# A change to a kernel

A Trainium2 kernel in Tile. Each change is traced through the code before it is run; then its result is given, and at the end why.

## The inputs

From the reference program:

~~~python
D_MODEL = 1024
BATCH = 1
SEQ = 512
DEPTH = 4
CHUNK = 64
N_MIXERS = 3
N_GLA = (DEPTH + 2) // 3
N_MLA = (DEPTH + 1) // 3
N_CONV = DEPTH // 3
ALPHA = (2 * DEPTH) ** 0.25
BETA = (8 * DEPTH) ** -0.25
LN_EPS = 1e-5
RMS_EPS = 1e-6
PLE_DIM = 256
D_FF = 4 * D_MODEL
MAX_OFFSET = 4096
GLA_HEADS = 4
GLA_DK = D_MODEL // 2 // GLA_HEADS
GLA_DV = D_MODEL // GLA_HEADS
GLA_GATE_RANK = 16
GLA_TAU = 16.0
GLA_HK = GLA_HEADS * GLA_DK
GLA_HV = GLA_HEADS * GLA_DV
GLA_SPLITS = [GLA_HK, 2 * GLA_HK, 2 * GLA_HK + GLA_HV, 2 * GLA_HK + GLA_HV + D_MODEL]
GLA_IN = 2 * GLA_HK + GLA_HV + D_MODEL + GLA_GATE_RANK
MLA_HEADS = 8
MLA_NOPE = 128
MLA_ROPE = 64
MLA_V = 128
MLA_Q_RANK = 256
MLA_KV_RANK = 256
MLA_IN = MLA_Q_RANK + MLA_KV_RANK + MLA_ROPE
ROPE_BASE = 10000.0
Q_BLOCK = 128
CONV_WIDTH = 3
kernel_name = 'hybrid_gla_mla_shortconv_deepnorm_trunk'
~~~

The reference program's inputs, by name, type and shape:

~~~text
x: float32 [1, 512, 1024]
p: float32 [4, 1, 512, 256]
positions: int32 [1, 512]
gla_w_in: float32 [2, 1024, 3088]
gla_w_gate_up: float32 [2, 16, 512]
gla_b_gate: float32 [2, 512]
gla_norm_g: float32 [2, 256]
gla_w_out: float32 [2, 1024, 1024]
mla_w_in: float32 [1, 1024, 576]
mla_q_norm: float32 [1, 256]
mla_kv_norm: float32 [1, 256]
mla_w_uq: float32 [1, 256, 1536]
mla_w_ukv: float32 [1, 256, 2048]
mla_w_out: float32 [1, 1024, 1024]
conv_w_in: float32 [1, 1024, 3072]
conv_w: float32 [1, 3, 1024]
conv_w_out: float32 [1, 1024, 1024]
ln_g: float32 [4, 2, 1024]
ln_b: float32 [4, 2, 1024]
mlp_w1: float32 [4, 1024, 4096]
mlp_w2: float32 [4, 4096, 1024]
ple_w_gate: float32 [4, 1024, 1024]
ple_w_proj: float32 [4, 256, 1024]
~~~

## The kernel

This version passes the check below.

~~~python
import math
from contextlib import ExitStack
import numpy as np
import concourse.bass as bass
import concourse.tile as tile
from concourse import mybir
from concourse._compat import with_exitstack
F32 = mybir.dt.float32
F32R = mybir.dt.float32r
I32 = mybir.dt.int32
AF = mybir.ActivationFunctionType
ALU = mybir.AluOpType
AX = mybir.AxisListType
ENG = mybir.EngineType
P = 128
T = 512
NT = T // P
D = 1024
KB = D // P
DEPTH = 4
ALPHA = (2 * DEPTH) ** 0.25
LN_EPS = 1e-5
RMS_EPS = 1e-6
GH = 4
TAU = 16.0
AHEAD = 1
LEVELS = (64, 32, 16, 8, 4, 2, 1)
MH = 8
NEG = -1.0e30
MAGIC = 12582912.0
PIECE = 512
def _pieces(x, bits, n):
    out = []
    for _ in range(n - 1):
        s = 2.0 ** (bits - 1 - math.floor(math.log2(abs(x))))
        c = math.floor(x * s) / s
        out.append(c)
        x -= c
    out.append(float(np.float32(x)))
    return out
@with_exitstack
def trunk(ctx: ExitStack, tc: tile.TileContext, I: dict, out: bass.AP, layers=range(DEPTH)):
    nc = tc.nc
    V, A, G, PE, SP = nc.vector, nc.scalar, nc.gpsimd, nc.tensor, nc.sync
    wraw = ctx.enter_context(tc.tile_pool(name="wraw", bufs=2))
    wspl = ctx.enter_context(tc.tile_pool(name="wspl", bufs=4))
    r8 = ctx.enter_context(tc.tile_pool(name="r8", bufs=10))
    xnp = ctx.enter_context(tc.tile_pool(name="xnp", bufs=4))
    t2 = ctx.enter_context(tc.tile_pool(name="t2", bufs=8))
    gbp = ctx.enter_context(tc.tile_pool(name="gbp", bufs=1))
    cp = ctx.enter_context(tc.tile_pool(name="cp", bufs=1))
    sm = ctx.enter_context(tc.tile_pool(name="sm", bufs=2))
    pp = ctx.enter_context(tc.tile_pool(name="pp", bufs=8, space=bass.MemoryType.PSUM))
    dp = ctx.enter_context(tc.tile_pool(name="dp", bufs=2, space=bass.MemoryType.DRAM))
    ctx.enter_context(tc.manual_schedule(engines={ENG.PE}))
    cnt = [0]
    def nm(s):
        cnt[0] += 1
        return f"{s}_{cnt[0]}"
    def ring(shape, dt=F32):
        return r8.tile(shape, dt, tag="r8", name=nm("r"))
    def tmp(dt=F32, shape=(P, T)):
        return t2.tile(list(shape), dt, tag="t2", name=nm("t"))
    def bank():
        return pp.tile([P, T], F32, tag="ps", name=nm("ps"))
    def small(n, tag, bufs=2):
        return sm.tile([P, n], F32, tag=tag, name=nm(tag), bufs=bufs)
    def f(ap):
        return ap.bitcast(F32)
    def split(h, l, src, pre=None):
        A.copy(h, src)
        return V.tensor_tensor(out=l, in0=src, in1=f(h), op=ALU.subtract)
    def wload(ap, n=2048):
        raw = wraw.tile([P, 2048], F32, tag="raw", name=nm("raw"))
        h = wspl.tile([P, 2048], F32R, tag="wh", name=nm("wh"))
        l = wspl.tile([P, 2048], F32R, tag="wl", name=nm("wl"))
        SP.dma_start(raw[:, :n], ap)
        for c in range(0, n, PIECE):
            split(h[:, c : c + PIECE], l[:, c : c + PIECE], raw[:, c : c + PIECE])
        return h, l
    def v3(pair, c):
        return tuple(t.rearrange("p (k c) -> p k c", c=c) for t in pair)
    def mm3(o, a, b, start, stop):
        (ah, al), (bh, bl) = a, b
        PE.matmul(o, ah, bh, start=start, stop=False)
        PE.matmul(o, ah, bl, start=False, stop=False)
        PE.matmul(o, al, bh, start=False, stop=stop)
    ident = cp.tile([P, P], F32, tag="ident", name="ident")
    masks = cp.tile([P, len(LEVELS) + 1, P], I32, tag="masks", name="masks")
    ones = cp.tile([P, P], F32R, tag="ones", name="ones")
    nhalf = cp.tile([P, 4], F32, tag="nhalf", name="nhalf")
    bgate = cp.tile([P, 2, 4], F32, tag="bgate", name="bgate")
    normg = cp.tile([P, 2, 2], F32, tag="normg", name="normg")
    convw = cp.tile([P, 3, KB], F32, tag="convw", name="convw")
    freq = cp.tile([P, 2], F32, tag="freq", name="freq")
    perm = cp.tile([P, P], F32R, tag="perm", name="perm")
    def load_constants():
        V.memset(nhalf, -0.5)
        V.memset(f(ones), 1.0)
        praw = tmp()[:, :P]
        for t, n in ((bgate, "gla_bg"), (ident, "c_ident"), (masks, "c_masks"), (normg, "gla_ng"), (convw, "conv_w"),
                     (freq, "c_freq"), (praw, "c_perm")):
            SP.dma_start(t, I[n])
        A.copy(perm, praw)
    pend = []
    def flush(n=None):
        k = len(pend) if n is None else min(n, len(pend))
        for _ in range(k):
            pend.pop(0)()
    def rstd_of(dst, src, n, scale, eps):
        V.tensor_scalar(out=dst, in0=src, scalar1=scale, scalar2=eps, op0=ALU.mult, op1=ALU.add)
        G.tensor_tensor(out=dst, in0=dst, in1=nhalf[:, :n], op=ALU.pow)
    def ln_half(z, st, hf):
        V.bn_stats(st[:, 6 * hf : 6 * hf + 6], z[:, hf * 512 : hf * 512 + 512])
    def ln_apply(z, st, gb):
        mv = small(2, "mv")
        V.bn_aggr(mv, st.rearrange("p (a b) -> p a b", b=6))
        rs = small(1, "rs")
        rstd_of(rs, mv[:, 1:2], 1, 1.0, LN_EPS)
        V.scalar_tensor_tensor(out=z, in0=z, scalar=mv[:, 0:1], in1=gb[:, 0, :], op0=ALU.subtract, op1=ALU.mult)
        V.scalar_tensor_tensor(out=z, in0=z, scalar=rs, in1=gb[:, 1, :], op0=ALU.mult, op1=ALU.add)
    def ln_tr(t, z, xh, xl):
        for c in range(2):
            ps = bank().rearrange("p (k q) -> p k q", q=P)
            for k in range(4):
                PE.transpose(ps[:, k, :], z[:, (c * 4 + k) * P : (c * 4 + k + 1) * P], ident)
            sl = slice(t * P, t * P + P)
            split(xh[c][:, :, sl], xl[c][:, :, sl], ps)
    def new_xT():
        xh = [ring([P, 4, T], F32R) for _ in range(2)]
        xl = [ring([P, 4, T], F32R) for _ in range(2)]
        return xh, xl
    def load_gb(i, j):
        gb = gbp.tile([P, 2, D], F32, tag="gb", name=nm("gb"))
        SP.dma_start(gb[:, 0, :], I["ln_g"][2 * i + j : 2 * i + j + 1, :].broadcast_to([P, D]))
        SP.dma_start(gb[:, 1, :], I["ln_b"][2 * i + j : 2 * i + j + 1, :].broadcast_to([P, D]))
        return gb
    def xk(x, k, sl=slice(None)):
        xh, xl = x
        return xh[k // 4][:, k % 4, sl], xl[k // 4][:, k % 4, sl]
    def stat_group(w, cb, x, nk=KB, sl=slice(None), o=None, hooks={}):
        ps = bank() if o is None else o
        for k in range(nk):
            if k in hooks:
                hooks[k]()
            c = slice(cb * P, cb * P + P)
            mm3(ps[:, sl], (w[0][:, k, c], w[1][:, k, c]), xk(x, k, sl), k == 0, k == nk - 1)
        return ps
    def nat_group(lhs, ws, t, hooks={}):
        ps = bank()
        n = len(ws) * 4
        for k in range(n):
            if k in hooks:
                hooks[k]()
            w = ws[k // 4]
            mm3(ps, lhs(k, t), (w[0][:, k % 4, :], w[1][:, k % 4, :]), k == 0, k == n - 1)
        return ps
    def add_norm(lhs, unit, xn, gb, scaled, pre=None):
        sts = [small(12, f"st{t}", 1) for t in range(NT)]
        new = []
        for hf in range(2):
            ws = [v3(wload(unit(hf, c)), 512) for c in range(2)]
            for t in range(NT):
                hk = pre(t) if hf == 0 and pre else {}
                if hf == 1 and t >= 2:
                    new = new or [new_xT()]
                    hk = {5: lambda t=t: ln_tr(t - 2, xn[t - 2], *new[0])}
                ps = nat_group(lhs, ws, t, hk)
                z = xn[t][:, hf * 512 : hf * 512 + 512]
                if scaled:
                    V.scalar_tensor_tensor(out=z, in0=z, scalar=ALPHA, in1=ps, op0=ALU.mult, op1=ALU.add)
                else:
                    V.tensor_tensor(out=z, in0=z, in1=ps, op=ALU.add)
                ln_half(xn[t], sts[t], hf)
                if hf == 1:
                    ln_apply(xn[t], sts[t], gb)
        return new[0]
    def out_proj(i, lhs, wname, j, xn, pre=None):
        return add_norm(lhs, lambda hf, c: I[wname][j, hf, c], xn, load_gb(i, 0), True, pre)
    def mlp(i, x, xn):
        def hidden_out(ps, hh, hl, fb):
            r = tmp()
            A.activation(r, ps, AF.Relu)
            A.activation(r, r, AF.Square)
            split(hh[:, fb, :], hl[:, fb, :], r)
        hid = {}
        def up(g):
            ws = [v3(wload(I["mlp_w1"][i, 2 * g + u]), 256) for u in range(2)]
            hh, hl = ring([P, 4, T], F32R), ring([P, 4, T], F32R)
            hid[g] = (hh, hl)
            if g > 0:
                for fb in range(4):
                    hidden_out(stat_group(ws[fb // 2], fb % 2, x), hh, hl, fb)
                return
            pss = [bank() for _ in range(4)]
            for half in range(2):
                for fb in range(4):
                    hk = {}
                    if half == 0 and fb in (1, 3):
                        hk = {2: lambda t=2 + fb // 2: ln_tr(t, xn[t], *x)}
                    stat_group(ws[fb // 2], fb % 2, x, sl=slice(half * 256, half * 256 + 256), o=pss[fb], hooks=hk)
                    if half == 1:
                        hidden_out(pss[fb], hh, hl, fb)
        def lhs_of(g):
            hs = [hid.pop(2 * g), hid.pop(2 * g + 1)]
            def lhs(k, t):
                s = slice(t * P, t * P + P)
                return tuple(h[:, k % 4, s] for h in hs[k // 4])
            return lhs
        def down(g):
            lhs = lhs_of(g)
            for hf in range(2):
                ws = [v3(wload(I["mlp_w2"][i, hf, 2 * g + c]), 512) for c in range(2)]
                for t in range(NT):
                    ps = nat_group(lhs, ws, t)
                    z = xn[t][:, hf * 512 : hf * 512 + 512]
                    if g == 0:
                        V.scalar_tensor_tensor(out=z, in0=z, scalar=ALPHA, in1=ps, op0=ALU.mult, op1=ALU.add)
                    else:
                        V.tensor_tensor(out=z, in0=z, in1=ps, op=ALU.add)
        up(0)
        up(1)
        for g in range(3):
            up(2 * g + 2)
            down(g)
            up(2 * g + 3)
        return add_norm(lhs_of(3), lambda hf, c: I["mlp_w2"][i, hf, 6 + c], xn, load_gb(i, 1), False)
    def ple(i, x, xn, last):
        pT = v3(wload(I["pT"][i], 1024), 512)
        wp = v3(wload(I["ple_proj"][i]), 1024)
        proj = [ring([P, 4, T]) for _ in range(2)]
        for db in range(KB):
            ps = bank()
            for k in range(2):
                c = slice(db * P, db * P + P)
                mm3(ps, (wp[0][:, k, c], wp[1][:, k, c]), (pT[0][:, k, :], pT[1][:, k, :]), k == 0, k == 1)
            A.copy(proj[db // 4][:, db % 4, :], ps)
            if db == 1:
                ln_tr(2, xn[2], *x)
            if db == 5:
                ln_tr(3, xn[3], *x)
        if not last:
            nh, nl = new_xT()
            xd = dp.tile([T, D], F32, tag="xd", name=nm("xd"))
        else:
            nh = nl = xd = None
        ins = None
        for db in range(KB):
            if db % 2 == 0:
                wg = v3(wload(I["ple_gate"][i, db // 2]), 256)
            xh, xl = xk(x, db)
            xs = tmp()
            V.tensor_tensor(out=xs, in0=f(xh), in1=f(xl), op=ALU.add)
            sg = tmp()
            if last and db == KB - 1:
                ps = bank()
                for q in range(2):
                    sl = slice(256 * q, 256 * q + 256)
                    stat_group(wg, db % 2, x, sl=sl, o=ps)
                for q in range(2):
                    sl = slice(256 * q, 256 * q + 256)
                    A.activation(sg[:, sl], ps[:, sl], AF.Sigmoid)
                    V.tensor_tensor(out=sg[:, sl], in0=sg[:, sl], in1=proj[db // 4][:, db % 4, sl], op=ALU.mult)
                    V.tensor_tensor(out=sg[:, sl], in0=sg[:, sl], in1=xs[:, sl], op=ALU.add)
                    SP.dma_start(out[db * P : db * P + P, sl], sg[:, sl])
                continue
            ps = stat_group(wg, db % 2, x)
            A.activation(sg, ps, AF.Sigmoid)
            V.tensor_tensor(out=sg, in0=sg, in1=proj[db // 4][:, db % 4, :], op=ALU.mult)
            V.tensor_tensor(out=sg, in0=sg, in1=xs, op=ALU.add)
            if last:
                SP.dma_start(out[db * P : db * P + P, :], sg)
                continue
            ins = split(nh[db // 4][:, db % 4, :], nl[db // 4][:, db % 4, :], sg)
            def back(sg=sg, db=db):
                ps = bank().rearrange("p (t q) -> p t q", q=P)
                for t in range(NT):
                    PE.transpose(ps[:, t, :], sg[:, t * P : t * P + P], ident)
                o = tmp()
                o3 = o.rearrange("p (t q) -> p t q", q=P)
                A.copy(o3, ps)
                SP.dma_start(xd.rearrange("(t p) d -> p t d", p=P)[:, :, db * P : db * P + P], o3)
            pend.append(back)
            if len(pend) > 2:
                flush(1)
        return (nh, nl), xd, ins
    def load_xn(xd, after):
        xn = []
        with tc.issue_after(after.ins):
            for t in range(NT):
                z = xnp.tile([P, D], F32, tag="xn", name=nm("xn"))
                A.dma_start(z, xd[t * P : t * P + P, :])
                xn.append(z)
        return xn
    def gla(i, j, x, xd, first=None):
        em, exps = [], []
        k4, q4, T4 = ring([P, GH, T]), ring([P, GH, T]), ring([P, GH, T])
        def load(name, u):
            return v3(wload(I[name][j, u]), 256)
        w = load("gla_k", 0) if first is None else v3(first[:2], 256)
        pss = [bank(), bank()]
        for k in range(KB):
            for h in range(2):
                c = slice(h * P, h * P + P)
                mm3(pss[h], (w[0][:, k, c], w[1][:, k, c]), xk(x, k), k == 0, k == KB - 1)
        for h in range(2):
            A.copy(k4[:, h, :], pss[h])
        if first is None:
            graw = wraw.tile([P, 2048], F32, tag="raw", name=nm("raw"))
            SP.dma_start(graw[:, :1536], I["gla_g"][j])
        else:
            graw = first[2]
        gs = wspl.tile([P, 2048], F32R, tag="wh", name=nm("wh"))
        ul = wspl.tile([P, 2048], F32R, tag="wl", name=nm("wl"))
        r32, s32 = (w[:, :1024].rearrange("p (n c) -> p n c", c=32) for w in (graw, gs))
        A.copy(s32[:, :, 0:16], r32[:, :, 0:16])
        V.tensor_tensor(out=s32[:, :, 16:32], in0=r32[:, :, 16:32], in1=f(s32[:, :, 0:16]), op=ALU.subtract)
        uc = slice(1024, 1536)
        A.copy(gs[0:64, uc], graw[0:64, uc])
        A.copy(ul[64:128, uc], graw[64:128, uc])
        V.tensor_tensor(out=gs[64:128, uc], in0=graw[64:128, uc], in1=f(ul[64:128, uc]), op=ALU.subtract)
        ps = bank()
        g8 = gs[:, :1024].rearrange("p (k c) -> p k c", c=P)
        for k in range(KB):
            xh, xl = xk(x, k)
            PE.matmul(ps, g8[:, k, :], xh, start=k == 0, stop=False)
            PE.matmul(ps, g8[:, k, :], xl, start=False, stop=k == KB - 1)
        gm = tmp(F32R)
        A.copy(gm, ps)
        for r0 in (32, 96):
            rows = slice(r0, r0 + 32)
            V.tensor_tensor(out=gm[rows], in0=ps[rows], in1=f(gm[rows]), op=ALU.subtract)
        flush()
        def gate_logs():
            for hh in range(GH):
                z = bank()
                c = slice(1024 + hh * P, 1024 + hh * P + P)
                PE.matmul(z, gs[:, c], gm, start=True, stop=True)
                b = bgate[:, j, hh : hh + 1]
                e = tmp()
                A.activation(e, z, AF.Abs, bias=b)
                m = tmp()
                V.tensor_scalar(out=m, in0=z, scalar1=b, scalar2=0.0, op0=ALU.add, op1=ALU.min)
                last = A.activation(e, e, AF.Exp, scale=-1.0)
                em.append((e, m))
            with tc.issue_after(last.ins):
                for hh, (e, m) in enumerate(em):
                    last = A.activation(e, e, AF.Ln, bias=1.0)
                    V.tensor_tensor(out=m, in0=m, in1=e, op=ALU.subtract)
                    for t in range(NT):
                        s = slice(t * P, t * P + P)
                        V.tensor_tensor_scan(T4[:, hh, s], f(ones), m[:, s], 0.0, ALU.mult, ALU.add)
            exps.append(last)
        w = load("gla_k", 1)
        if first is not None:
            load_constants()
        for cb in range(2):
            A.copy(k4[:, 2 + cb, :], stat_group(w, cb, x))
            if cb == 0:
                gate_logs()
        Pd = ring([P, GH, NT, P])
        St = [ring([P, 2, 3, 256]) for _ in range(2)]
        def act_exp(o, a):
            with tc.issue_after(exps[0].ins):
                exps.append(A.activation(o, a, AF.Exp, scale=1.0 / TAU))
        def tt(ap, t):
            return ap[:, t * P : t * P + P]
        def bank3():
            return bank().rearrange("p (t q) -> p t q", q=P)
        def single(h, mi, factors):
            e = []
            def prep():
                hl = tmp(F32R), tmp(F32R)
                split(*hl, factors())
                e.extend(hl)
            def mm():
                ps = bank()
                for n, m in enumerate(e):
                    PE.matmul(ps, ones, m, start=n == 0, stop=n == 1)
                keep(h, mi, ps.rearrange("p (t q) -> p t q", q=P))
            return prep, mm
        def keep(h, mi, ps):
            V.copy_predicated(Pd[:, h], masks[:, mi, :].unsqueeze(1).broadcast_to([P, NT, P]), ps)
        def own(h):
            def factors():
                y = tmp()
                V.tensor_tensor(out=y, in0=q4[:, h, :], in1=k4[:, h, :], op=ALU.mult)
                return y
            return single(h, len(LEVELS), factors)
        def neighbour(h):
            def factors():
                e = tmp()[:, : T // 2]
                y = tmp()
                t2v, k2v, y2v = (a.rearrange("p (n c) -> p n c", c=2) for a in (T4[:, h, :], k4[:, h, :], y))
                G.tensor_tensor(out=e, in0=t2v[:, :, 1], in1=t2v[:, :, 0], op=ALU.subtract)
                act_exp(e, e)
                for c in range(2):
                    V.tensor_tensor(out=y2v[:, :, c], in0=k2v[:, :, 1 - c], in1=e, op=ALU.mult)
                V.tensor_tensor(out=y, in0=y, in1=q4[:, h, :], op=ALU.mult)
                return y
            return single(h, len(LEVELS) - 1, factors)
        def level(h, li):
            e = []
            def prep():
                b = LEVELS[li]
                nb = T // (2 * b)
                d = tmp()
                tv = T4[:, h, :].rearrange("p (n c b) -> p n c b", c=2, b=b)
                dv = d.rearrange("p (n c b) -> p n c b", c=2, b=b)
                ref = tv[:, :, 0, b - 1 : b].broadcast_to([P, nb, b])
                G.tensor_tensor(out=dv[:, :, 0, :], in0=ref, in1=tv[:, :, 0, :], op=ALU.subtract)
                G.tensor_tensor(out=dv[:, :, 1, :], in0=tv[:, :, 1, :], in1=ref, op=ALU.subtract)
                act_exp(d, d)
                kE = tmp()
                V.tensor_tensor(out=kE, in0=k4[:, h, :], in1=d, op=ALU.mult)
                qE = tmp()
                (G if li % 2 else V).tensor_tensor(out=qE, in0=q4[:, h, :], in1=d, op=ALU.mult)
                e.extend((kE, qE))
            def mm():
                ps = bank3()
                for t in range(NT):
                    PE.matmul(ps[:, t, :], tt(e[0], t), tt(e[1], t), start=True, stop=True)
                if li:
                    keep(h, li, ps)
                else:
                    A.copy(Pd[:, h], ps)
                    G.memset(Pd[64:128, h, :, 0:64], 0.0)
            return prep, mm
        def inter(h):
            e = {}
            def prep():
                e["g"] = small(3, "gend")
                t3 = T4[:, h, :].rearrange("p (t q) -> p t q", q=P)[:, 0:3, :]
                act_exp(e["g"], t3[:, :, P - 1])
                d = e["d"] = tmp()[:, : 3 * P]
                G.tensor_tensor(out=d.rearrange("p (t q) -> p t q", q=P),
                                in0=t3[:, :, P - 1 : P].broadcast_to([P, 3, P]), in1=t3, op=ALU.subtract)
                act_exp(d, d)
                V.tensor_tensor(out=d, in0=k4[:, h, : 3 * P], in1=d, op=ALU.mult)
            def turn():
                ps = bank()
                for t in range(3):
                    PE.transpose(tt(ps, t), tt(e["d"], t), ident)
                kI = e["k"] = tmp()[:, : 3 * P]
                A.copy(kI, ps[:, : 3 * P])
            def mm():
                st = St[h // 2][:, h % 2]
                for n in range(2):
                    ps = bank()
                    os = [(t, ps[:, t % 2 * 256 : t % 2 * 256 + 256]) for t in range(2 * n, min(2 * n + 2, 3))]
                    for t, o in os:
                        PE.matmul(o, tt(e["k"], t), v[t][:, h * 256 : h * 256 + 256], start=True, stop=True)
                    for t, o in os:
                        if t == 0:
                            A.copy(st[:, 0, :], o)
                        else:
                            V.scalar_tensor_tensor(out=st[:, t, :], in0=st[:, t - 1, :], scalar=e["g"][:, t : t + 1],
                                                   in1=o, op0=ALU.mult, op1=ALU.add)
            return [(prep, turn), (lambda: None, mm)]
        def q_in(h):
            def prep():
                eT = tmp()
                act_exp(eT, T4[:, h, :])
                V.tensor_tensor(out=q4[:, h, :], in0=q4[:, h, :], in1=eT, op=ALU.mult)
            return (lambda: None), prep
        items = []
        for h in range(GH):
            mine = [level(h, li) for li in range(len(LEVELS) - 1)] + [neighbour(h), own(h)]
            more = [(inter(h - 1), (2, 5))] if 0 < h < 3 else [(inter(2), (1, 3)), (inter(3), (4, 6))] if h == 3 else []
            for n, m in enumerate(mine):
                items.append(m)
                items += [it[at.index(n)] for it, at in more if n in at]
            items.append(q_in(h))
        prepped, done, groups = [0], [0], [0]
        def step(last=False):
            groups[0] += 1
            while done[0] < len(items) and (last or done[0] * 17 < groups[0] * len(items)):
                while prepped[0] < min(done[0] + 1 + AHEAD, len(items)):
                    items[prepped[0]][0]()
                    prepped[0] += 1
                items[done[0]][1]()
                done[0] += 1
        for u in range(2):
            w = load("gla_q", u)
            for cb in range(2):
                h = 2 * u + cb
                A.mul(q4[:, h, :], stat_group(w, cb, x), 128.0 ** -0.5)
                if h >= 2:
                    step()
        v = [xnp.tile([P, D], F32, tag="xn", name=nm("v")) for _ in range(NT)]
        for hf in range(2):
            ws = [v3(wload(I["gla_v"][j, hf, c]), 512) for c in range(2)]
            for t in range(NT):
                ps = nat_group(lambda k, t: xk(x, k, slice(t * P, t * P + P)), ws, t)
                vi = A.copy(v[t][:, hf * 512 : hf * 512 + 512], ps)
                step()
        r = [ring([P, 4, T]) for _ in range(2)]
        for u in range(4):
            w = load("gla_r", u)
            for cb in range(2):
                b = 2 * u + cb
                A.copy(r[b // 4][:, b % 4, :], stat_group(w, cb, x))
                step()
        step(True)
        for b in range(KB):
            rb = r[b // 4][:, b % 4, :]
            with tc.issue_after(exps[-1].ins):
                A.activation(rb, rb, AF.Silu)
            V.tensor_scalar(out=rb, in0=rb, scalar1=normg[:, j, b % 2 : b % 2 + 1], scalar2=None, op0=ALU.mult)
        if xd is None:
            xd = I["x"]
        xn = load_xn(xd, vi)
        oT = [None] * NT
        osc = {}
        def pv(t):
            ss = small(4, "ss")
            pss = []
            osc[t] = [tmp(), tmp()]
            for hp in range(2):
                ps = bank()
                pss.append(ps)
                for hh in range(2):
                    h = 2 * hp + hh
                    o = ps[:, hh * 256 : hh * 256 + 256]
                    if t:
                        PE.matmul(o, q4[:, h, t * P : t * P + P], St[hp][:, hh, t - 1, :], start=True, stop=False)
                    PE.matmul(o, Pd[:, h, t, :], v[t][:, h * 256 : h * 256 + 256], start=t == 0, stop=True)
                for hh in range(2):
                    h = 2 * hp + hh
                    o = ps[:, hh * 256 : hh * 256 + 256]
                    c = slice(hh * 256, hh * 256 + 256)
                    A.activation(osc[t][hp][:, c], o, AF.Square, accum_out=ss[:, h : h + 1])
            rs = small(4, "rs4")
            rstd_of(rs, ss, 4, 1.0 / 256, RMS_EPS)
            for hp in range(2):
                o = osc[t][hp]
                for hh in range(2):
                    h = 2 * hp + hh
                    c = slice(hh * 256, hh * 256 + 256)
                    V.tensor_scalar(out=o[:, c], in0=pss[hp][:, c], scalar1=rs[:, h : h + 1], scalar2=None, op0=ALU.mult)
        def gate(t):
            oT[t] = ring([P, 2, KB, P], F32R)
            for c in range(2):
                ps = bank().rearrange("p (k q) -> p k q", q=P)
                for k in range(4):
                    PE.transpose(ps[:, k, :], osc[t][c][:, k * P : k * P + P], ident)
                y = tmp()
                y3 = y.rearrange("p (k q) -> p k q", q=P)
                V.tensor_tensor(out=y3, in0=ps, in1=r[c][:, :, t * P : t * P + P], op=ALU.mult)
                split(oT[t][:, 0, c * 4 : c * 4 + 4, :], oT[t][:, 1, c * 4 : c * 4 + 4, :], y3)
        def pre(t):
            if t == 0:
                pv(0)
                pv(1)
                pv(2)
                gate(0)
                pv(3)
                gate(1)
                return {4: lambda: gate(2)}
            return {4: lambda: gate(3)} if t == 1 else {}
        return out_proj(i, lambda k, t: (oT[t][:, 0, k, :], oT[t][:, 1, k, :]), "gla_out", j, xn, pre), xn
    def mla(i, x, xd, dep):
        gq = gbp.tile([P, 2, D], F32, tag="gb", name=nm("gq"))
        gain = gq[:, 0, 0:512]
        SP.dma_start(gq[:, 0, 0:512], I["mla_gain"][0:1, :].broadcast_to([P, 512]))
        posi = gq[:, 0, 512:1024].bitcast(I32)
        SP.dma_start(posi, I["pos"].broadcast_to([P, T]))
        misc = ring([P, 2, T])
        COS, SIN = misc[:, 0, :], misc[:, 1, :]
        ws = [v3(wload(I["mla_c"][c]), 512) for c in range(2)]
        cn = []
        cT = (ring([P, 4, T], F32R), ring([P, 4, T], F32R))
        def c_tr(t):
            ps = bank().rearrange("p (k q) -> p k q", q=P)
            for k in range(4):
                PE.transpose(ps[:, k, :], cn[t][:, k * P : k * P + P], ident)
            sl = slice(t * P, t * P + P)
            split(cT[0][:, :, sl], cT[1][:, :, sl], ps)
        for t in range(NT):
            hk = {6: lambda t=t: c_tr(t - 1)} if t else {5: flush}
            ps = nat_group(lambda k, t: xk(x, k, slice(t * P, t * P + P)), ws, t, hk)
            ss = small(2, "ss2")
            o = tmp()
            for c in range(2):
                cc = slice(c * 256, c * 256 + 256)
                sq = A.activation(o[:, cc], ps[:, cc], AF.Square, accum_out=ss[:, c : c + 1])
            rs = small(2, "rs2")
            rstd_of(rs, ss, 2, 1.0 / 256, RMS_EPS)
            for c in range(2):
                cc = slice(c * 256, c * 256 + 256)
                V.scalar_tensor_tensor(out=o[:, cc], in0=ps[:, cc], scalar=rs[:, c : c + 1], in1=gain[:, cc],
                                       op0=ALU.mult, op1=ALU.mult)
            cn.append(o)
        wk = v3(wload(I["mla_kr"], 1024), 128)
        ps_kr = stat_group(wk, 0, x, hooks={6: lambda: c_tr(3)})
        with tc.issue_after(dep.ins):
            V.tensor_copy(SIN, posi)
            V.tensor_scalar(out=SIN, in0=SIN, scalar1=freq[:, 0:1], scalar2=None, op0=ALU.mult)
            V.tensor_scalar(out=COS, in0=SIN, scalar1=1.0 / (2 * math.pi), scalar2=MAGIC, op0=ALU.mult, op1=ALU.add)
            V.tensor_scalar(out=COS, in0=COS, scalar1=MAGIC, scalar2=None, op0=ALU.subtract)
            for c in _pieces(2 * math.pi, 8, 4):
                V.scalar_tensor_tensor(out=SIN, in0=COS, scalar=-c, in1=SIN, op0=ALU.mult, op1=ALU.add)
            tp = float(np.float32(2 * math.pi))
            pi = float(np.nextafter(np.float32(math.pi), np.float32(0)))
            V.tensor_scalar(out=COS, in0=SIN, scalar1=pi, scalar2=-tp, op0=ALU.is_gt, op1=ALU.mult)
            V.tensor_tensor(out=SIN, in0=SIN, in1=COS, op=ALU.add)
            V.tensor_scalar(out=COS, in0=SIN, scalar1=-pi, scalar2=tp, op0=ALU.is_lt, op1=ALU.mult)
            V.tensor_tensor(out=SIN, in0=SIN, in1=COS, op=ALU.add)
            V.tensor_scalar(out=SIN, in0=SIN, scalar1=pi, scalar2=-pi, op0=ALU.min, op1=ALU.max)
            V.scalar_tensor_tensor(out=COS, in0=SIN, scalar=-1.0, in1=SIN, op0=ALU.mult, op1=ALU.max)
            V.tensor_scalar(out=COS, in0=COS, scalar1=-1.0, scalar2=math.pi / 2, op0=ALU.mult, op1=ALU.add)
            with tc.issue_after(sq.ins):
                A.activation(COS, COS, AF.Sin)
                A.activation(SIN, SIN, AF.Sin)
            V.tensor_scalar(out=SIN, in0=SIN, scalar1=freq[:, 1:2], scalar2=None, op0=ALU.mult)
        def rope(put, ps, scale):
            h, l, y = tmp(F32R), tmp(F32R), tmp()
            A.mul(h, ps, scale)
            V.scalar_tensor_tensor(out=l, in0=ps, scalar=scale, in1=f(h), op0=ALU.mult, op1=ALU.subtract)
            V.scalar_tensor_tensor(out=y, in0=ps, scalar=scale, in1=COS, op0=ALU.mult, op1=ALU.mult)
            def fin():
                sw = bank()
                PE.matmul(sw, perm, h, start=True, stop=False)
                PE.matmul(sw, perm, l, start=False, stop=True)
                z = tmp()
                V.tensor_tensor(out=z, in0=sw, in1=SIN, op=ALU.mult)
                V.tensor_tensor(out=y, in0=y, in1=z, op=ALU.add)
                put(y)
            pend.append(fin)
        kr = ring([P, 2, T], F32R)
        rope(lambda y: split(kr[:, 0, :], kr[:, 1, :], y), ps_kr, 1.0)
        def lat_group(w, cb, b0):
            ps = bank()
            for k in range(2):
                c = slice(cb * P, cb * P + P)
                mm3(ps, (w[0][:, k, c], w[1][:, k, c]), (cT[0][:, b0 + k, :], cT[1][:, b0 + k, :]), k == 0, k == 1)
            return ps
        wv = v3(wload(I["mla_uv"]), 1024)
        v = [xnp.tile([P, D], F32, tag="xn", name=nm("v")) for _ in range(NT)]
        def values(t):
            for hf in range(2):
                ps = bank()
                for k in range(2):
                    c = slice(hf * 512, hf * 512 + 512)
                    s = slice(t * P, t * P + P)
                    mm3(ps, (cT[0][:, 2 + k, s], cT[1][:, 2 + k, s]), (wv[0][:, k, c], wv[1][:, k, c]), k == 0, k == 1)
                dst = v[t][:, hf * 512 : hf * 512 + 512]
                vi = A.copy(dst, ps)
            return vi
        for t in range(NT - 1):
            values(t)
            if t == 1:
                flush()
        qs = 192.0 ** -0.5
        qr = ring([P, 4, T], F32R), ring([P, 4, T], F32R)
        wr = v3(wload(I["mla_uqr"], 1024), 512)
        top, low = slice(0, 64), slice(64, 128)
        def q_rope(b):
            even, odd = (qr[b // 2][:, 2 * (b % 2) + e, :] for e in range(2))
            def put(y):
                x = tmp(F32R)
                A.copy(even[top], y[top])
                A.copy(x[low], y[low])
                V.tensor_tensor(out=x[top], in0=y[top], in1=f(even[top]), op=ALU.subtract)
                V.tensor_tensor(out=odd[low], in0=y[low], in1=f(x[low]), op=ALU.subtract)
                G.dma_start(even[low], x[top])
                G.dma_start(odd[top], x[low])
            rope(put, lat_group(wr, b, 0), qs)
        q_rope(0)
        wq = v3(wload(I["mla_uqn"]), 1024)
        wk = v3(wload(I["mla_uk"]), 1024)
        prob, probT, obank, heads = {}, {}, {}, {}
        def head(h):
            qk = heads[h] = ring([P, 4, T], F32R)
            ps = lat_group(wq, h, 0)
            A.mul(qk[:, 0, :], ps, qs)
            V.scalar_tensor_tensor(out=qk[:, 1, :], in0=ps, scalar=qs, in1=f(qk[:, 0, :]), op0=ALU.mult, op1=ALU.subtract)
            split(qk[:, 2, :], qk[:, 3, :], lat_group(wk, h, 2))
        def score(h, t):
            ps = bank()
            n = (t + 1) * P
            sl = slice(t * P, t * P + P)
            qk = heads[h]
            mm3(ps[:, :n], (qk[:, 0, sl], qk[:, 1, sl]), (qk[:, 2, :n], qk[:, 3, :n]), True, False)
            for p in range(2):
                PE.matmul(ps[:, :n], qr[h // 4][:, h % 4, sl], kr[:, p, :n], start=False, stop=p == 1)
            V.memset(ps[0:64, n - 64 : n], NEG)
            mx = small(1, "mx", 4)
            V.tensor_reduce(out=mx, in_=ps[:, :n], axis=AX.X, op=ALU.max, negate=True)
            e = tmp()
            sme = small(1, "sme", 4)
            A.activation(e[:, :n], ps[:, :n], AF.Exp, bias=mx, accum_out=sme)
            V.reciprocal(sme, sme)
            V.tensor_scalar(out=e[:, :n], in0=e[:, :n], scalar1=sme, scalar2=None, op0=ALU.mult)
            prob[h, t] = e
        items = [(h, t) for h in range(MH) for t in range(NT)]
        head(0)
        flush()
        head(1)
        for n in range(3):
            score(*items[n])
        vi = values(NT - 1)
        head(2)
        xn = load_xn(xd, vi)
        oT = {}
        def ptr(h, t):
            e = prob.pop((h, t))
            ps = bank()
            for s in range(t + 1):
                PE.transpose(ps[:, s * P : s * P + P], e[:, s * P : s * P + P], ident)
            pt = tmp()
            n = (t + 1) * P
            if t % 2:
                A.copy(pt[:, :n], ps[:, :n])
            else:
                V.tensor_copy(pt[:, :n], ps[:, :n])
            probT[h, t] = pt
        def pvm(h, t):
            if t == 0:
                obank[h] = bank()
            o = obank[h]
            pt = probT.pop((h, t))
            for s in range(t + 1):
                PE.matmul(o[:, t * P : t * P + P], v[s][:, h * P : h * P + P], pt[:, s * P : s * P + P],
                          start=s == 0, stop=s == t)
            if t == NT - 1:
                if h % 2 == 0:
                    oT[h // 2] = ring([P, 4, T], F32R)
                split(oT[h // 2][:, h % 2, :], oT[h // 2][:, 2 + h % 2, :], obank.pop(h))
        def advance(n):
            if n < len(items):
                score(*items[n])
                if n % NT == 3 and 2 < n // NT + 2 < MH:
                    head(n // NT + 2)
                if n % 8 == 4 and n // 8 < 3:
                    q_rope(n // 8 + 1)
                if n % 8 == 6:
                    flush()
            if 0 <= n - 3 < len(items):
                ptr(*items[n - 3])
            if 0 <= n - 5 < len(items):
                pvm(*items[n - 5])
        for n in range(3, len(items) + 2):
            advance(n)
        def pre(t):
            return {n + 1: lambda n=n: advance(len(items) + 2 + n) for n in range(3)} if t == 0 else {}
        def lhs(k, t):
            s = slice(t * P, t * P + P)
            return oT[k // 2][:, k % 2, s], oT[k // 2][:, 2 + k % 2, s]
        return out_proj(i, lhs, "mla_out", 0, xn, pre), xn
    def conv(i, x, xd):
        oT = []
        xn = None
        for u in range(4):
            wc = [v3(wload(I["conv_in"][s, u]), 256) for s in range(1)]
            if u % 2 == 0:
                oT.append((ring([P, 4, T], F32R), ring([P, 4, T], F32R)))
            ct, zt = [], []
            for cb in range(2):
                ps = stat_group(wc[0], cb, x)
                c = tmp()
                ci = A.copy(c, ps)
                ct.append(c)
                flush()
            wu = v3(wload(I["conv_in"][1, u]), 256)
            for cb in range(2):
                b = 2 * u + cb
                ps = stat_group(wu, cb, x)
                y = ct[cb]
                V.tensor_tensor(out=y, in0=y, in1=ps, op=ALU.mult)
                z = tmp()
                V.tensor_scalar(out=z, in0=y, scalar1=convw[:, 2, b : b + 1], scalar2=None, op0=ALU.mult)
                for d in (1, 2):
                    V.scalar_tensor_tensor(out=z[:, d:], in0=y[:, : T - d], scalar=convw[:, 2 - d, b : b + 1],
                                           in1=z[:, d:], op0=ALU.mult, op1=ALU.add)
                zt.append(z)
            wb = v3(wload(I["conv_in"][2, u]), 256)
            for cb in range(2):
                b = 2 * u + cb
                ps = stat_group(wb, cb, x)
                z = zt[cb]
                V.tensor_tensor(out=z, in0=z, in1=ps, op=ALU.mult)
                split(oT[b // 4][0][:, b % 4, :], oT[b // 4][1][:, b % 4, :], z)
            if u == 2:
                xn = load_xn(xd, ci)
        def lhs(k, t):
            s = slice(t * P, t * P + P)
            return oT[k // 4][0][:, k % 4, s], oT[k // 4][1][:, k % 4, s]
        return out_proj(i, lhs, "conv_out", 0, xn), xn
    x = new_xT()
    first = wraw.tile([P, 2048], F32, tag="raw", name="raw_first")
    fh = wspl.tile([P, 2048], F32R, tag="wh", name="wh_first")
    fl = wspl.tile([P, 2048], F32R, tag="wl", name="wl_first")
    raws = [tmp() for _ in range(KB)]
    for k0, k1 in ((0, 1), (1, 2), (2, 4), (4, 6), (6, 8)):
        c = slice(256 * k0, 256 * k1)
        SP.dma_start(first[:, c], I["gla_k"][0, 0][:, c])
        split(fh[:, c], fl[:, c], first[:, c])
        for k in range(k0, k1):
            SP.dma_start(raws[k], I["xT"][k // 4][:, k % 4 * T : k % 4 * T + T])
        for k in range(k0, k1):
            split(x[0][k // 4][:, k % 4, :], x[1][k // 4][:, k % 4, :], raws[k])
    graw = wraw.tile([P, 2048], F32, tag="raw", name="raw_gate")
    SP.dma_start(graw[:, :1536], I["gla_g"][0])
    xd, dep = None, None
    layers = list(layers)
    for i in layers:
        if i % 3 == 0:
            xln, xn = gla(i, i // 3, x, xd if xd is not None else I["x"], (fh, fl, graw) if i == 0 else None)
        elif i % 3 == 1:
            xln, xn = mla(i, x, xd if xd is not None else I["x"], dep)
        else:
            xln, xn = conv(i, x, xd if xd is not None else I["x"])
        x2 = mlp(i, xln, xn)
        x, xd, dep = ple(i, x2, xn, i == layers[-1])
def _stat(w, cols=256):
    w = np.asarray(w)
    k, n = w.shape
    return w.reshape(k // P, P, n // cols, cols).transpose(2, 1, 0, 3).reshape(n // cols, P, -1)
def _mov(w):
    w = np.asarray(w)
    k, n = w.shape
    return w.reshape(k // 512, 4, P, n // 512, 512).transpose(3, 0, 2, 1, 4).reshape(n // 512, k // 512, P, 2048)
def _kblk(w):
    w = np.asarray(w)
    k, n = w.shape
    return w.reshape(k // P, P, n).transpose(1, 0, 2).reshape(P, -1)
def _layout(a):
    a = {k: np.asarray(v) for k, v in a.items()}
    o = {}
    x = a["x"][0]
    o["x"] = x
    o["xT"] = x.T.reshape(2, 4, P, T).transpose(0, 2, 1, 3).reshape(2, P, 2048)
    o["pT"] = np.stack([_kblk(p[0].T) for p in a["p"]])
    o["pos"] = a["positions"]
    gi = a["gla_w_in"]
    o["gla_q"] = np.stack([_stat(w[:, 0:512]) for w in gi])
    o["gla_k"] = np.stack([_stat(w[:, 512:1024]) for w in gi])
    o["gla_v"] = np.stack([_mov(w[:, 1024:2048]) for w in gi])
    o["gla_r"] = np.stack([_stat(w[:, 2048:3072]) for w in gi])
    g = []
    for w, up in zip(gi, a["gla_w_gate_up"]):
        g.append(np.concatenate([_kblk(np.tile(w[:, 3072:3088], (1, 8))), np.tile(up, (8, 1))], axis=1))
    o["gla_g"] = np.stack(g)
    o["gla_bg"] = a["gla_b_gate"].reshape(2, 4, P).transpose(2, 0, 1)
    o["gla_ng"] = a["gla_norm_g"].reshape(2, 2, P).transpose(2, 0, 1)
    o["gla_out"] = np.stack([_mov(w) for w in a["gla_w_out"]])
    mi = a["mla_w_in"][0]
    o["mla_c"] = _mov(mi[:, 0:512])[0]
    o["mla_kr"] = _kblk(np.tile(mi[:, 512:576], (1, 2)))
    o["mla_gain"] = np.concatenate([a["mla_q_norm"], a["mla_kv_norm"]], axis=1)
    uq = a["mla_w_uq"][0].reshape(256, MH, 192)
    o["mla_uqn"] = _kblk(uq[:, :, :128].reshape(256, 1024))
    o["mla_uqr"] = _kblk(uq[:, :, 128:].reshape(256, 512))
    ukv = a["mla_w_ukv"][0].reshape(256, MH, 256)
    o["mla_uk"] = _kblk(ukv[:, :, :128].reshape(256, 1024))
    o["mla_uv"] = _kblk(ukv[:, :, 128:].reshape(256, 1024))
    o["mla_out"] = np.stack([_mov(w) for w in a["mla_w_out"]])
    ci = a["conv_w_in"][0]
    o["conv_in"] = np.stack([_stat(ci[:, 1024:2048]), _stat(ci[:, 2048:3072]), _stat(ci[:, 0:1024])])
    o["conv_w"] = a["conv_w"][0].reshape(3, KB, P).transpose(2, 0, 1)
    o["conv_out"] = np.stack([_mov(w) for w in a["conv_w_out"]])
    o["ln_g"] = a["ln_g"].reshape(8, D)
    o["ln_b"] = a["ln_b"].reshape(8, D)
    o["mlp_w1"] = np.stack([_stat(w) for w in a["mlp_w1"]])
    o["mlp_w2"] = np.stack([_mov(w) for w in a["mlp_w2"]])
    o["ple_gate"] = np.stack([_stat(w) for w in a["ple_w_gate"]])
    o["ple_proj"] = np.stack([_kblk(w) for w in a["ple_w_proj"]])
    o.update(_consts())
    return {k: np.ascontiguousarray(v) for k, v in o.items()}
def _consts():
    o = {"c_ident": np.eye(P, dtype=np.float32)}
    s, t = np.meshgrid(np.arange(P), np.arange(P), indexing="ij")
    m = np.zeros((P, len(LEVELS) + 1, P), np.int32)
    m[:, -1, :] = s == t
    for n, b in enumerate(LEVELS):
        pair = (s // (2 * b) == t // (2 * b)) & (s // b != t // b)
        m[:, n, :] = pair & (s < t) if b == 64 else pair
    o["c_masks"] = m
    j = np.arange(P)
    inv = (10000.0 ** (-np.arange(32) * 2.0 / 64)).astype(np.float32)
    o["c_freq"] = np.stack([inv[j % 32], np.where(j % 64 < 32, -1.0, 1.0)], axis=1).astype(np.float32)
    pm = np.zeros((P, P), np.float32)
    pm[j ^ 32, j] = 1.0
    o["c_perm"] = pm
    return o
def build(nc, arrays, layers=range(DEPTH)):
    I = {}
    for name, a in arrays.items():
        I[name] = nc.dram_tensor(f"in_{name}", a.shape, mybir.dt.from_np(a.dtype), kind="ExternalInput").ap()
    out = nc.dram_tensor("out_0_dram", (D, T), F32, kind="ExternalOutput").ap()
    with tile.TileContext(nc) as tc:
        trunk(tc, I, out, layers)
def kernel(**inputs):
    import concourse.bacc as bacc
    from concourse.bass_utils import run_bass_kernel_spmd
    nc = bacc.Bacc("TRN2", target_bir_lowering=False, num_devices=1)
    arrays = _layout(inputs)
    build(nc, arrays)
    r = run_bass_kernel_spmd(nc, [{f"in_{k}": v for k, v in arrays.items()}], core_ids=[0])
    return np.ascontiguousarray(r.results[0]["out_0_dram"].T).reshape(1, T, D)
~~~

## The check

Each version is built for the chip and then run in the instruction-level simulator with its race detector on. The run must end, and the outputs must be finite and agree with the reference within bounds. A version can fail by a data race, a semaphore race, a deadlock, NaN or inf, wrong values, a read of memory that it has not written, or a refusal by the build. The simulator fills memory that was never written with NaN and refuses most reads of bytes that still belong to an earlier tile. Tile gives a tile its slot at its first write; tiles of one tag take their slots in the order in which the code first writes them, while other ready work may be reordered; a deadlock over slots is found when the kernel is built.

## Change 1, to the kernel above

~~~diff
--- before.py
+++ after.py
@@ -23,7 +23,8 @@
 RMS_EPS = 1e-6
 GH = 4
 TAU = 16.0
-AHEAD = 1
+AHEAD = 2
+Q0, Q1 = 0, 2
 LEVELS = (64, 32, 16, 8, 4, 2, 1)
 MH = 8
 NEG = -1.0e30
@@ -164,7 +165,7 @@
                 hk = pre(t) if hf == 0 and pre else {}
                 if hf == 1 and t >= 2:
                     new = new or [new_xT()]
-                    hk = {5: lambda t=t: ln_tr(t - 2, xn[t - 2], *new[0])}
+                    hk = {4: lambda t=t: ln_tr(t - 2, xn[t - 2], *new[0])}
                 ps = nat_group(lhs, ws, t, hk)
                 z = xn[t][:, hf * 512 : hf * 512 + 512]
                 if scaled:
@@ -465,7 +466,7 @@
             return (lambda: None), prep
         items = []
         for h in range(GH):
-            mine = [level(h, li) for li in range(len(LEVELS) - 1)] + [neighbour(h), own(h)]
+            mine = [level(h, 0), own(h), level(h, 1), neighbour(h)] + [level(h, li) for li in range(2, len(LEVELS) - 1)]
             more = [(inter(h - 1), (2, 5))] if 0 < h < 3 else [(inter(2), (1, 3)), (inter(3), (4, 6))] if h == 3 else []
             for n, m in enumerate(mine):
                 items.append(m)
@@ -474,7 +475,7 @@
         prepped, done, groups = [0], [0], [0]
         def step(last=False):
             groups[0] += 1
-            while done[0] < len(items) and (last or done[0] * 17 < groups[0] * len(items)):
+            while done[0] < len(items) and (last or done[0] * 18 < groups[0] * len(items)):
                 while prepped[0] < min(done[0] + 1 + AHEAD, len(items)):
                     items[prepped[0]][0]()
                     prepped[0] += 1
@@ -647,10 +648,6 @@
                 dst = v[t][:, hf * 512 : hf * 512 + 512]
                 vi = A.copy(dst, ps)
             return vi
-        for t in range(NT - 1):
-            values(t)
-            if t == 1:
-                flush()
         qs = 192.0 ** -0.5
         qr = ring([P, 4, T], F32R), ring([P, 4, T], F32R)
         wr = v3(wload(I["mla_uqr"], 1024), 512)
@@ -666,7 +663,12 @@
                 G.dma_start(even[low], x[top])
                 G.dma_start(odd[top], x[low])
             rope(put, lat_group(wr, b, 0), qs)
+        values(0)
+        values(1)
+        flush()
         q_rope(0)
+        values(2)
+        flush()
         wq = v3(wload(I["mla_uqn"]), 1024)
         wk = v3(wload(I["mla_uk"]), 1024)
         prob, probT, obank, heads = {}, {}, {}, {}
@@ -694,12 +696,11 @@
             V.tensor_scalar(out=e[:, :n], in0=e[:, :n], scalar1=sme, scalar2=None, op0=ALU.mult)
             prob[h, t] = e
         items = [(h, t) for h in range(MH) for t in range(NT)]
+        vi = values(NT - 1)
         head(0)
-        flush()
         head(1)
         for n in range(3):
             score(*items[n])
-        vi = values(NT - 1)
         head(2)
         xn = load_xn(xd, vi)
         oT = {}
@@ -732,9 +733,9 @@
                 score(*items[n])
                 if n % NT == 3 and 2 < n // NT + 2 < MH:
                     head(n // NT + 2)
-                if n % 8 == 4 and n // 8 < 3:
+                if n % 8 == Q0 and n // 8 < 3:
                     q_rope(n // 8 + 1)
-                if n % 8 == 6:
+                if n % 8 == Q1:
                     flush()
             if 0 <= n - 3 < len(items):
                 ptr(*items[n - 3])
~~~

### Trace

1. The hunks, in order.
 - `AHEAD = 2`; new names `Q0, Q1 = 0, 2`.
 - `add_norm`: the `ln_tr` hook moves from k=5 to k=4 (PE order, one PSUM bank, the `new_xT` rings).
 - `gla` `mine`: `own` and `neighbour` move forward (tag t2, tile `Pd`).
 - `step`: 17 becomes 18.
 - `mla`: the loop over `values(0..2)` with its flush moves after the `wr` load and around `q_rope(0)`, with a second flush.
 - `values(NT - 1)` moves before `head(0)`, and the flush after `head(0)` goes.
 - `advance`: q_rope fires at `n % 8 == Q0`, flush at `n % 8 == Q1`.

2. `AHEAD = 2`: does tag t2 (8 slots) overflow? Before item x's mm, items up to x+2 are prepped. A level keeps kE and qE, with d as a third during prep; `own` and `neighbour` also peak at 3 and keep 2. Three plain items peak at 2+2+3 = 7. With an `inter`, kI lives from turn to mm. For h=1 the order is M0 M1 M2 Ia M3 M4 M5 Ib M6 M7 Q. At x=M3: kI 1, M3 2, M4 2, prep of M5 3, which makes 8 of 8. At x=Ib: 1+2+3 = 6. For h=3 the order is M0 M1 Ia M2 M3 Ib M4 Ja M5 M6 Jb M7 Q, so at most two M items stand beside kI; x=M3 gives 1+2+3 = 6. At Q, eT joins two prepped items: 5. It fits exactly.

3. Order in `mine`: can a later write spoil `Pd`? Item `level(h, 0)` is still first, and `A.copy(Pd[:, h], ps)` with the memset fills the whole block. Every other item goes through `copy_predicated` with its own mask; `c_masks` pairs are disjoint between levels and the diagonal is separate, so their order is free. `q_in(h)`, which overwrites `q4`, remains last for the head, and its prep is empty. The list still has 8 entries, so the `at` indices hold.

4. Factor 18: items number 9+11+11+13 = 44, and step groups 2+8+8 = 18. Item n runs at the first g with 18n < 44g. `inter(0)` mm is index 16: 288 < 308 gives g=7, after the hf=0 copies of v at groups 3 to 6. `inter(2)` mm is index 36, g=15, after hf=1 (groups 7 to 10). Index 43 runs at g=18, and `step(True)` covers any rest.

5. Does the later schedule jam the r8 ring against PSUM? Before `r[1]` the ring holds x 4, k4, q4, T4, Pd, St[0], r[0] = 10. `r[1]` (b=4, group 15) and `St[1]` therefore wait until x is released after b=7's matmuls. Banks held meanwhile: b4, two for `inter(2)` (group 15), b5, b6, two for `inter(3)` (index 41, g=17), then b7: 8 of 8 only at the last. M6 needs one more when 5 are held. Indices 42 and 43 fall after b7. PE reaches the end of x, so the ring moves on.

6. Hook at k=4: `ln_tr(t - 2, ...)` reads `xn[t-2]`, whose `ln_apply` was issued two groups earlier and depends only on earlier PE work. One transient bank is taken, as at k=5. Nothing is read sooner than its write, since Tile tracks that dependency.

7. The `mla` moves. Weight tiles wv, wr, wq, wk are live together: four wh and four wl slots, with no further wload until out_proj. The `kr` rope (pend) is flushed after `values(1)`; `q_rope(0)`'s fin is flushed after `values(2)`. Both come before `score(0, 0)`, which reads `kr` and `qr[0][:, 0, :]`, so removing the flush after `head(0)` loses nothing there. `values(3)` writes `v[3]` long before `pvm` reads it, and vi is still an ACT copy ahead of `load_xn`.

8. The new q_rope schedule. `q_rope(b)` fills `qr[b // 2][:, 2 * (b % 2) + e, :]` for e = 0, 1: heads 2b and 2b+1. All of b = 1, 2, 3 must come from `if n % 8 == Q0 and n // 8 < 3: q_rope(n // 8 + 1)`. For b=1 this needs n=0. Who calls `advance(0)`? The loop is `for n in range(3, len(items) + 2)`, and items 0 to 2 go straight to `score(*items[n])`. First trips n=3 to 7: n % 8 is 3 to 7, so no call. n=8: `q_rope(2)`. n=16: `q_rope(3)`. n=24: 24 // 8 = 3, refused. The former condition gave n=4, 12, 20, hence b=1, 2, 3.

9. Is heads 2 and 3's data written elsewhere? The only other caller is `q_rope(0)`, which writes slices 0 and 1 of `qr[0]`; `q_rope(2)` and `q_rope(3)` write `qr[1]`. So `qr[0][:, 2, :]` and `qr[0][:, 3, :]` have no writer. At n=8, `advance` runs `score(2, 0)`, whose `PE.matmul(ps[:, :n], qr[h // 4][:, h % 4, sl], kr[:, p, :n], ...)` reads `qr[0][:, 2, 0:128]`. This is part of a tile whose slot was given at the first write to slice 0. Those bytes were never written under this tile; the ring slot has earlier owners, such as the x tiles.

10. Could the build stop earlier in this loop? The rope's three t2 tiles at n=8 and n=16 fall at the same n % 4 as 12 and 20 did, with ptr's PE transposes freeing prob tiles regardless of them. `qr[1]` first written at n=10 gives misc, cT 2, kr, qr 2, h2, h3, oT0 = 9 rings; at n=11 h2 ends as h4 begins. No slot cycle appears. For heads 4 to 7, `q_rope(2)` is flushed at n=10 before n=16, and `q_rope(3)` at n=18 before n=24.

11. Weighing. Steps 2 to 7 close, with 8 of 8 t2 slots at M3. Step 9 is certain on every schedule: layer 1's `score(2, 0)` reads rope columns nobody wrote. The forecast is a refused read of memory never written, or still another tile's, ahead of any NaN in an output.

Verdict before the run: it reads memory that it has not written, or goes out of bounds (chance of passing: 2 in 100).

### Result

The version read memory that it had not written, or went out of bounds.

~~~text
RuntimeError: Attempt to read data for sbuf tensor r_703_5219 (id: 510) accessed memory that's potentially conflicting with
  - r_568_4357 (line 62, id: 419)
~~~

## Trying a fix

Steps 8 and 9 found this: `r_703_5219` is likely `qr[0]`, and the conflicting `r_568_4357`, from line 62, an earlier ring tile. `Q0 = 0` set it off. The repair tried here supplies `q_rope(1)` and its flush in the prologue, which owns items 0 to 2.

~~~diff
--- before.py
+++ after.py
@@ -702,4 +702,8 @@
         for n in range(3):
             score(*items[n])
+            if n == Q0:
+                q_rope(1)
+            if n == Q1:
+                flush()
         head(2)
         xn = load_xn(xd, vi)
~~~

`q_rope(1)` follows `score(0, 0)` and its fin follows `score(0, 2)`, so slices 2 and 3 of `qr[0]` are written before `score(2, 0)` at n=8. New t2 tiles: three probabilities, h, l, y, z and x, at most 8 of 8 slots; h and l go after the `perm` matmuls, which wait on no later tile. No ring tile is added. A fault hidden behind the refused read remains possible, though the build had already finished. Chance of passing: 88 in 100.

The patched version passed the check.

The pass bears out the missing call: with `q_rope(1)` and its flush in the prologue, the refused read is gone. The patch cures the fault and gives up no part of the change, since `Q0` and `Q1` keep their meaning for items 0 to 2. By the code, one call with a flush before `head(1)` would also serve. No hunk was tested alone, and the patched version was not run on a chip.

## Why change 1 failed

The rule, that a tile's bytes must be written before they are read, comes from the check and the message. Holding a slot is not enough: `q_rope(0)` gave `qr[0]` its slot but filled only part of it. Before the change, `n % 8 == 4` protected these lines, because its first match lies inside the loop of `advance`. On a chip. By the code, the scores of heads 2 and 3 would use leftover bytes.

The trace in hindsight. The forecast of the trace was right, and steps 8 and 9 decided it. Recounted, these hold: 44 items, 18 groups, index 16 at group 7, index 36 at group 15, 8 of 8 t2 slots at M3, 9 rings at n = 10. The patched version keeps every hunk of change 1, the removed flush after `head(0)` included, so its pass bears out what steps 2 to 7 conclude, together and for the simulator, but none of them alone. The one bank of steps 1 and 6 is a miscount: `ln_tr` calls `bank()` once for each `c`, so it takes two banks, at k=4 as at k=5. Counting the `nm` calls in code order turns the try's likely reading of the two tiles into a firm one, and bears out step 9's "such as the x tiles": the former owner is half of the high part of `x2` in layer 0.

To carry over. When the trip that triggers a call inside a loop is shifted, list the trips that match against the loop's real start and end, and check that each index of the tile being filled still gets its call before its first reader.
